# A change to a kernel

A Trainium2 kernel in raw Bass. Each change is traced through the code before it is run; then its result is given, and at the end why.

## The inputs

From the reference program:

~~~python
D_MODEL = 1024
BATCH = 1
SEQ = 256
DEPTH = 1
SB_WIDTH = D_MODEL // 2
SB_HEAD_DIM = 64
SB_HEADS = SB_WIDTH // SB_HEAD_DIM
SB_BLOCK = 128
HGRN_WIDTH = D_MODEL // 2
HGRN_HEAD_DIM = 128
HGRN_HEADS = HGRN_WIDTH // HGRN_HEAD_DIM
HGRN_CHUNK = 64
N_EXPERTS = 32
TOP_K = 4
D_FF = D_MODEL
SWIGLU_ALPHA = 1.702
SWIGLU_LIMIT = 7.0
EXPERT_BLOCK = 128
DEEPNORM_ALPHA = (2 * DEPTH) ** 0.25
DEEPNORM_BETA = (8 * DEPTH) ** -0.25
LN_EPS = 1e-5
RMS_EPS = 1e-6
IN_SPLITS = (SB_WIDTH, SB_WIDTH, SB_WIDTH, HGRN_WIDTH, HGRN_WIDTH, HGRN_WIDTH, HGRN_WIDTH, D_MODEL, D_MODEL)
IN_WIDTH = sum(IN_SPLITS)
D_CONV = D_MODEL
CONV_A_WIDTH = 3
EXPAND = 2
D_INNER = EXPAND * D_MODEL
HEAD_DIM = 64
N_HEADS = D_INNER // HEAD_DIM
N_GROUPS = 4
D_STATE = 128
SSD_CONV_WIDTH = 4
CHUNK = 128
D_XBC = D_INNER + 2 * N_GROUPS * D_STATE
D_FF_2 = 2816
FFN_CONV_WIDTH = 3
N_IN = 2 * D_MODEL + 3 * D_CONV + D_INNER + D_XBC + N_HEADS
EPS = 1e-5
DT_MIN = 1e-3
DT_MAX = 1e-1
def setup_inputs(seed=0):
    out = dict(first_inputs(seed))
    for name, value in second_inputs(seed + 1).items():
        if name != "x":
            out[name + "_2"] = value
    return out
def setup_inputs(seed=0):
    import zlib
    import numpy as np
    out = dict(_drawn_inputs(seed))
    spreads = {}
    factors = {'hgrn_lb_logits': 8.0,
     'hgrn_norm_g': 4.742,
     'router_b': 4.801,
     'expert_b_up': 8.0,
     'expert_b_down': 8.0,
     'ssd_conv_b_2': 4.252,
     'd_skip_2': 8.0,
     'ssd_norm_w_2': 5.812,
     'norm_ffn_w_2': 4.445,
     'ffn_conv_b_2': 6.36,
     'final_norm_w_2': 2.781}
    for name, (base, spread) in spreads.items():
        noise = np.random.default_rng([zlib.crc32(name.encode()), seed]).standard_normal(out[name].shape)
        drawn = base * np.exp(spread * noise) if base else spread * noise
        out[name] = __import__('jax').numpy.asarray(drawn.astype(out[name].dtype))
    for name, factor in factors.items():
        out[name] = (out[name] * factor).astype(out[name].dtype)
    return out
~~~

## The kernel

This version passes the check below. Parts that the changes do not touch are left out, as marked.

~~~python
from collections import namedtuple
from contextlib import ExitStack
import numpy as np
import concourse.bass as bass
from concourse import mybir
from concourse.alu_op_type import AluOpType as ALU
FP32 = mybir.dt.float32
F32R = mybir.dt.float32r
INT32 = mybir.dt.int32
ACT = mybir.ActivationFunctionType
LOG_EXP = "natural_log_exp_and_others"
AX = mybir.AxisListType
P = 128
T = 256
TT = T // P
D = 1024
KD = D // P
COLS = 256
RING = 3
SB_HEADS, SB_DIM = 8, 64
HG_HEADS, HG_DIM = 4, 128
N_EXPERTS, TOP_K, SLOTS = 32, 4, 64
EXPERT_UNITS, PLACES, ROUND = 6, 8, 4
# ... lines 24 to 29 stand in the diff
LN_EPS, HG_EPS, RMS_EPS = 1e-5, 1e-6, 1e-5
NEG = -1.0e30
HALVES = [64, 32, 16, 8, 4, 2, 1]
SHARED = ["identity", "strict_upper", "causal", "strict_lower", "ones", "mean512", "stack_iota"]
MIXER1 = ["neg_tri", "neg_diag", "neg_ones", "mean128"] + [f"level{h}" for h in HALVES]
def shape_constants():
    a, b = np.arange(P)[:, None], np.arange(P)[None, :]
    c = {
        "identity": a == b,
        "strict_upper": a < b,
        "causal": a <= b,
        "strict_lower": a > b,
        "ones": np.ones((P, P)),
        "mean512": np.full((P, P), 1.0 / 512),
        "stack_iota": np.where(b < 64, a % 64 == b, b - 64.0),
        "neg_tri": -1.0 * (a >= b),
        "neg_diag": np.where(a < b, 0.0, NEG),
        "neg_ones": -np.ones((P, P)),
        "mean128": np.full((P, P), 1.0 / 128),
    }
    for h in HALVES:
        position, block = np.where(b < 64, a, P - 1 - a), b % 64 // h
        c[f"level{h}"] = (position // (2 * h) == block) & (position % (2 * h) < h)
    return np.concatenate([np.asarray(c[n], np.float32) for n in SHARED + MIXER1], axis=1)
class Shared:
    pass
Programs = namedtuple("Programs", "sync gpsimd scalar vector tensor")
class Count:
    def __init__(self, eng, sem):
# ... lines 59 to 65 left out
class Stream:
    def __init__(self, s, sem, name, w_hi, w_lo):
        self.s, self.w_hi, self.w_lo = s, w_hi, w_lo
        self.full = s.raw_full[name]
# ... lines 70 to 72 left out
    def load(self, sp, q, s, src, kt, cols):
        n = 3 * q + s
        if not (isinstance(q, int) and q == 0):
            sp.wait_ge(self.lo_done, n - 2)
        dst = self.s.raw[:, s, 0:kt * cols].rearrange("p (k n) -> p k n", k=kt)
        sp.dma_start(dst, src).then_inc(self.full[s], 16)
    def hi(self, act, q, s, size, gemms=None):
        act.wait_ge(self.full[s], 16 * (q + 1))
        if gemms is not None:
            act.wait_ge(self.gemm_done, gemms)
        act.activation(self.w_hi[:, s, 0:size], self.s.raw[:, s, 0:size], ACT.Copy).then_inc(self.hi_done, 1)
    def lo(self, dve, q, s, size):
        dve.wait_ge(self.hi_done, 3 * q + s + 1)
        dve.tensor_tensor(self.w_lo[:, s, 0:size], self.s.raw[:, s, 0:size],
# ... lines 87 to 90 left out
class FrontStream:
    SLOTS = RING + 1
    def __init__(self, s, sem, w_hi, spare, spare_low):
        self.full, self.w_hi = s.raw_full["m1"], w_hi
        self.slots = [s.raw[:, i, :] for i in range(RING)] + [spare[:, :]]
        self.low_slots = [s.raw_low[:, i, :] for i in range(RING)] + [spare_low[:, :]]
        self.hi_done, self.lo_done, self.gemm_done = sem("m1_hi_done"), sem("m1_lo_done"), sem("m1_gemm_done")
    def raw(self, n):
        return self.slots[(n + 2) % self.SLOTS]
    def low(self, n):
        return self.low_slots[(n + 2) % self.SLOTS]
    def load(self, sp, n, src, kt, cols, gemms=None):
        if gemms is not None:
            sp.wait_ge(self.gemm_done, gemms)
        dst = self.raw(n)[:, 0:kt * cols].rearrange("p (k n) -> p k n", k=kt)
        sp.dma_start(dst, src).then_inc(self.full[n % self.SLOTS], 16)
    def hi(self, act, n, gemms=None):
        act.wait_ge(self.full[n % self.SLOTS], 16 * (n // self.SLOTS + 1))
        if gemms is not None:
            act.wait_ge(self.gemm_done, gemms)
        act.activation(self.w_hi[:, n % RING, :], self.raw(n), ACT.Copy).then_inc(self.hi_done, 1)
    def lo(self, dve, n):
        dve.wait_ge(self.hi_done, n + 1)
        dve.tensor_tensor(self.low(n), self.raw(n), self.w_hi[:, n % RING, :].bitcast(FP32), ALU.subtract).then_inc(self.lo_done, 1)
# ... lines 115 to 165 left out
def inverse_root(act, own, dst, tmp, src, scale, bias, signal):
    own.add(act.activation(tmp, src, ACT.Ln, scale=scale, bias=bias))
    own.wait()
    act.activation(dst, tmp, ACT.Exp, scale=-0.5).then_inc(signal, 1)
def mixer1(nc, A, s, out_dbg=None):
    with ExitStack() as ctx:
        def sb(name, shape, dt=FP32):
            return ctx.enter_context(nc.sbuf_tensor(name, shape, dt))
        sems = []
        def sem(name):
            sems.append(nc.alloc_semaphore(name))
# ... lines 177 to 201 left out
        alpha_identity, gate_t = sb("alpha_identity", [P, P]), sb("gate_t", [N_EXPERTS, T])
# ... lines 203 to 262 left out
        s.alpha_identity, s.gate_t, s.g_ready, s.first_h_ready = alpha_identity, gate_t, g_ready, h_ready
# ... lines 264 to 269 left out
        def load_slot(sp, n, src, kt, cols):
            st.load(sp, n, src, kt, cols, gemms_after[n - st.SLOTS] if n >= st.SLOTS else None)
        def sync(sp):
            sp.dma_start(s.con[:, 0, :], A["constants"][:, 0:P]).then_inc(identity_loaded, 16)
            for t in range(TT):
                sp.dma_start(s.h[:, t, :], A["x"][0, t * P:t * P + P, :]).then_inc(x_loaded[t], 16)
            w_in = A["w_in"][0].rearrange("(k p) n -> p k n", p=P)
            for n, (seg, c) in enumerate(order):
# ... lines 278 to 282 left out
                if n == RING - 1:
                    rest = A["constants"][:, P:len(SHARED) * P].rearrange("p (n c) -> p n c", c=P)
                    sp.dma_start(s.con[:, 1:len(SHARED), :], rest).then_inc(con_loaded, 16)
                if n == RING + 1:
                    sp.dma_start(con1[:, :, :], A["constants"][:, len(SHARED) * P:].rearrange("p (n c) -> p n c", c=P)).then_inc(con1_loaded, 16)
                    sp.wait_ge(rows_zero, 1)
                    for name, (tile, r, rows) in s.row_map.items():
                        src = A[name]
# ... lines 291 to 295 left out
                        sp.dma_start(s.rows[r:r + rows, tile, :], src).then_inc(rows_loaded, 16)
                    sp.dma_start(s.dskip[0:16, :], A["d_skip_2"][0].rearrange("(j c) -> j c", c=2)).then_inc(small_loaded, 16)
                    sp.dma_start(rw[:, :, :], A["router_w"][0].rearrange("(k p) n -> p k n", p=P)).then_inc(small_loaded, 16)
                    sp.dma_start(rb[:, :], A["router_b"][0].partition_broadcast(P)).then_inc(small_loaded, 16)
                    b_up = A["expert_b_up"][0].rearrange("e (c n) -> (e c) n", n=512)
                    sp.dma_start(s.bias_rows[:, :], b_up).then_inc(bias_loaded, 16)
                    sp.dma_start(s.b_down[:, :], A["expert_b_down"][0]).then_inc(bias_loaded, 16)
                for j, p in EXTRA.items():
                    if p in EXTRA_AT and n == EXTRA_AT[p]:
                        s.load_expert_unit(sp, j, EXTRA_EXPERT, p)
            branch_w = [(name, c) for name in ("w_branch_sb", "w_branch_hgrn") for c in range(2)]
            for u, (name, c) in enumerate(branch_w):
                w = A[name][0].rearrange("(k p) n -> p k n", p=P)
                if u == NB_UNITS - 1:
                    sp.wait_ge(lv_mm, 9)
                    s.load_expert_unit(sp, 3, 0)
                load_slot(sp, NW + u, w[:, :, 512 * c:512 * c + 512], 4, 512)
            def load_out(u):
                c, kh = u // 2, u % 2
                w = A["w_out"][0].rearrange("(k p) n -> p k n", p=P)
                load_slot(sp, NW + NB_UNITS + u, w[:, 4 * kh:4 * kh + 4, 512 * c:512 * c + 512], 4, 512)
            sp.wait_ge(o_mm, 2)
            s.load_expert_unit(sp, 2, 0)
            load_out(0)
            load_out(1)
            sp.wait_ge(hg_done, 4)
            s.load_expert_unit(sp, 1, 0)
            load_out(2)
            sp.wait_ge(hgr_out, 4)
            sp.dma_start(ln_g, A["ln1_g"][0].partition_broadcast(P)).then_inc(ln_loaded, 16)
            sp.dma_start(ln_b, A["ln1_b"][0].partition_broadcast(P)).then_inc(ln_loaded, 16)
            load_out(3)
            s.load_expert_unit(sp, 4, 0)
            sp.wait_ge(st.gemm_done, gemms_after[NW + NB_UNITS + 1])
# ... lines 330 to 335 stand in the diff
            sp.wait_ge(h_ready, 2)
            sp.wait_ge(lg_mm, 2)
            s.load_expert_unit(sp, 9, EXTRA_EXPERT, EXTRA[9])
        def gpsimd(pool):
            pool.memset(s.rows[:, :, :], 0.0).then_inc(rows_zero, 1)
            pool.wait_ge(tri_mm, 8)
            for t in range(TT):
                pool.memset(score[:, 2 * t, :, :], 0.0).then_inc(levels_zero, 1)
        def scalar(act):
            own = Count(act, act_own)
            for c in range(4):
                act.wait_ge(tr_done, c + 1)
                act.activation(x_hi[:, 2 * c:2 * c + 2, :].rearrange("p a t -> p (a t)"), s.bank[2 + c][:, :], ACT.Copy).then_inc(tr_hi, 1)
            act.wait_ge(st.full[0], 16)
            for i in range(2):
                act.activation(half_unit(w_hi[:, 0, :], i), half_unit(st.raw(0), i), ACT.Copy).then_inc((first_hi, st.hi_done)[i], 1)
            for n in range(1, RING):
                split_hi(act, n)
            def evac(n, dst, func, scale=1.0):
                act.wait_ge(st.gemm_done, gemms_after[n])
                act.activation(dst, s.bank[n % 2][:, :], func, scale=scale).then_inc(evacuated[n % 2], 1)
                split_hi(act, n + 3)
            def pair(t, c):
                return t[:, 2 * c:2 * c + 2, :].rearrange("p a t -> p (a t)")
            def z_copy(g):
                for h in range(4):
                    act.wait_ge(z_mm, 4 * g + h + 1)
                    if g == 1 and h == 0:
                        act.wait_ge(pv_mm, 1)
# ... lines 365 to 465 left out
        def vector(dve):
# ... lines 467 to 481 left out
            for i in range(2):
                dve.wait_ge((first_hi, st.hi_done)[i], 1)
                dve.tensor_tensor(half_unit(st.low(0), i), half_unit(st.raw(0), i), half_unit(w_hi[:, 0, :], i).bitcast(FP32),
# ... lines 485 to 498 left out
            def low(dst, bank, hi, ready, signal):
                dve.wait_ge(ready[0], ready[1])
                dve.tensor_tensor(dst, bank, hi.bitcast(FP32), ALU.subtract).then_inc(signal, 1)
# ... lines 502 to 507 left out
            dve.tensor_copy(s.rows[0:16, 0, :].rearrange("p (a c) -> p a c", a=2),
# ... lines 509 to 690 left out
            def first_slots(t):
# ... lines 692 to 695 left out
                dve.tensor_scalar(s.onehot[:, t, :], C("stack_iota")[:, SLOTS:P], s.slot[:, t, 0:1], None, op0=ALU.is_equal).then_inc(s.first_onehot, 1)
# ... lines 697 to 708 left out
            for b in range(1, PASSES):
                step(dve.tensor_scalar(cnt[:, 10 + b:11 + b], cnt[:, 10:11], float(SLOTS * b), float(N_EXPERTS), op0=ALU.is_gt, op1=ALU.mult))
            for t in range(TT):
                for b in range(1, PASSES):
                    step(dve.tensor_scalar(s.slot[:, t, N_EXPERTS * b:N_EXPERTS * b + N_EXPERTS], rt[:, t, 5, :], -1.0 - SLOTS * b, None, op0=ALU.add))
# ... lines 714 to 728 left out
            step(dve.tensor_scalar(s.n_steps[0:1, 4:5], cnt[0:1, 15:16], float(N_EXPERTS - ROUND), 1.0 / ROUND, op0=ALU.add, op1=ALU.mult))
            step(dve.tensor_scalar(s.n_steps[0:1, 5:6], cnt[0:1, 15:16], float(N_EXPERTS - 2 * ROUND), 1.0 / ROUND, op0=ALU.add, op1=ALU.mult))
            step(dve.tensor_scalar(s.n_steps[0:1, 2:3], cnt[0:1, 15:16], float(N_EXPERTS - 2 * ROUND), float(EXPERT_UNITS), op0=ALU.add, op1=ALU.mult))
            step(dve.tensor_scalar(s.n_steps[0:1, 1:2], cnt[0:1, 15:16], float(N_EXPERTS), 1.0 / ROUND, op0=ALU.add, op1=ALU.mult))
            dve.wait_ge(g_ready, 2)
            own.wait()
        def tensor(pe):
            def zero_products(n):
                for i in range(n):
                    pe.matmul(s.bank[7][:, 0:256], lhsT=s.rows[:, 0, :], rhs=s.rows[:, 1:3, :].rearrange("p n c -> p (n c)"), start=True, stop=True)
# ... lines 739 to 748 left out
            def gemm(n):
                st_w = st.w(n, KD, COLS)
                pe.wait_ge(st.lo_done, n + 1)
                seg, half = order[n]
                if seg in TOKEN_MAJOR:
                    rows_out(pe, s.bank[0:2], st.w(n, 4, 512), 4, lambda part, k: (x_hi, x_lo)[part][:, 4 * half + k, :],
                             half == 0, half == 1, token_first, st.gemm_done,
                             wait_tile=(lambda t: wait_bank(pe, n + t)) if half == 0 else None)
# ... lines 757 to 818 left out
            for i in range(3):
                pe.transpose(s.bank[6][:, P * i:P * i + P], s.rows[:, i, :], C("identity")).then_inc(tr_done, 1)
# ... lines 821 to 901 left out
            for gk in range(4):
                m = pe.transpose(s.bank[4][:, P * gk:P * gk + P], s.bias_rows[:, gk:512:4], C("identity"))
# ... lines 904 to 944 left out
            pe.wait_ge(rb_ready, 1)
            turned_rows(1)
            keep_clock(1, SPARE)
            router(1)
            pe.wait_ge(h_ready, 1)
            s.residual_row(pe, 0, 0)
            m0, m1 = rt[:, 0, 1, :], rt[:, 1, 1, :]
            pe.wait_ge(mask_ready, 1)
            pe.matmul(s.bank[0][:, 64:64 + N_EXPERTS], lhsT=C("strict_upper"), rhs=m0, start=True, stop=True).then_inc(pos_mm, 1)
            pe.matmul(s.bank[3][:, 0:N_EXPERTS], lhsT=C("ones"), rhs=m0, start=True, stop=False)
            s.residual_row(pe, 0, 1)
            pe.wait_ge(mask_ready, 2)
            pe.matmul(s.bank[1][:, 64:64 + N_EXPERTS], lhsT=C("ones"), rhs=m0, start=True, stop=False)
            pe.matmul(s.bank[1][:, 64:64 + N_EXPERTS], lhsT=C("strict_upper"), rhs=m1, start=False, stop=True).then_inc(pos_mm, 1)
            pe.matmul(s.bank[3][:, 0:N_EXPERTS], lhsT=C("ones"), rhs=m1, start=False, stop=True).then_inc(pos_mm, 1)
            pe.wait_ge(h_ready, 2)
            s.residual_row(pe, 1, 0)
        return Programs(sync, gpsimd, scalar, vector, tensor), sems
def experts(nc, A, s):
    UNITS = EXPERT_UNITS
    DVE_STEPS = 5 + 2 * 2
    with ExitStack() as ctx:
        def sb(name, shape, dt=FP32):
            return ctx.enter_context(nc.sbuf_tensor(name, shape, dt))
        sems = []
        def sem(name):
            sems.append(nc.alloc_semaphore(name))
            return sems[-1]
# ... lines 973 to 987 stand in the diff
        stats = top[:, 2 * D:2 * D + 24].rearrange("p (t c s) -> p t c s", t=TT, c=2)
        mv = top[:, 2 * D + 24:2 * D + 32].rearrange("p (t c) -> p t c", t=TT)
        (unit_mm, first_mm, up_out, turned, bank_t_read, glu_ready, tanh_ready, act_ready, onehot_ready,
         gather_mm, gather_out, scatter_mm, scatter_out, y_out, scattered, bias_now_ready, dve_own) = (sem(n) for n in (
            "unit_mm", "first_mm", "up_out", "turned", "bank_t_read", "glu_ready", "tanh_ready", "act_ready", "onehot_ready",
            "gather_mm", "gather_out", "scatter_mm", "scatter_out", "y_out", "scattered", "bias_now_ready", "m2_dve_own"))
        ln_loaded, ln_own, act_own, var_ready, ln_rstd = (sem(n) for n in ("ln2_loaded", "ln_own", "m2_act_own", "m2_var_ready", "m2_ln_rstd"))
        rows_out, gather_turned, scaled_ready = sem("rows_out"), sem("gather_turned"), sem("scaled_ready")
        first_x_mm, first_x_out = sem("first_x_mm"), sem("first_x_out")
        gate_mm, gate_out = sem("gate_mm"), sem("gate_out")
        h_ready = s.h_ready
        C = lambda name: s.con[:, SHARED.index(name), :]
        iota = C("stack_iota")[:, SLOTS:P]
        ACC = 4
        U, TB = (s.bank[0], s.bank[1]), (s.bank[2], s.bank[3])
        rows = (slice(0, SLOTS), slice(SLOTS, P))
        GATE_STEP = 1
        FIRST_PARTS = ((0, 2), (2, 4), (4, KD))
        first_banks = (s.bank[2], s.bank[7], s.bank[3])
        def n_steps(eng):
            return eng.value_load(s.n_steps[0:1, 0:1], min_val=N_EXPERTS, max_val=PASSES * N_EXPERTS)
        def n_rounds(eng):
            return eng.value_load(s.n_steps[0:1, 1:2], min_val=N_EXPERTS // ROUND, max_val=PASSES * N_EXPERTS // ROUND)
        def last_step(eng):
            return eng.value_load(s.n_steps[0:1, 3:4], min_val=N_EXPERTS - 1, max_val=PASSES * N_EXPERTS - 1)
        def last_round(eng):
            return eng.value_load(s.n_steps[0:1, 4:5], min_val=N_EXPERTS // ROUND - 1, max_val=PASSES * N_EXPERTS // ROUND - 1)
        def early_round(eng):
            return eng.value_load(s.n_steps[0:1, 5:6], min_val=N_EXPERTS // ROUND - 2, max_val=PASSES * N_EXPERTS // ROUND - 2)
        def first_sync(sp):
            for j in range(PLACES, PLACES + ROUND * UNITS):
                sp.wait_ge(unit_mm, j - PLACES + 1)
                load(sp, j, j // UNITS)
        def sync(sp):
            n = n_steps(sp)
            rounds = n_rounds(sp)
            def reload(q, j):
                sp.wait_ge(unit_mm, q * (ROUND * UNITS) + (ROUND * UNITS + j + 1))
                load(sp, PLACES + j, (q * ROUND + (ROUND + (PLACES + j) // UNITS)) % N_EXPERTS)
            with sp.Fori(0, rounds - 3) as q:
                for j in range(ROUND * UNITS):
                    reload(q, j)
            released = sp.value_load(s.n_steps[0:1, 2:3], min_val=(N_EXPERTS - 2 * ROUND) * UNITS, max_val=(PASSES * N_EXPERTS - 2 * ROUND) * UNITS)
# ... lines 1031 to 1045 stand in the diff
            pass
        def act_rows_copy(act, i):
            act.wait_ge(gather_mm, i)
            act.activation(g_rows[:, :], TB[0][:, :], ACT.Copy).then_inc(rows_out, 1)
        def act_gather_copy(act, i):
            act.wait_ge(gather_turned, i)
            act.activation(xg[:, :, :].rearrange("p (c q) n -> p q c n", c=2), TB[0][:, :].rearrange("p (q c n) -> p q c n", q=4, c=2),
                           ACT.Copy).then_inc(gather_out, 1)
        def act_step(act, i, last=False):
            act.wait_ge(first_mm, i + 1)
            act.activation(up_rows[:, 0, :], U[0][:, :], ACT.Copy).then_inc(up_out, 1)
            act.wait_ge(unit_mm, i * UNITS + 4)
            act.activation(up_rows[:, 1, :], U[1][:, :], ACT.Copy).then_inc(up_out, 1)
            for b in range(2):
                act.wait_ge(glu_ready, i * 2 + b + 1)
                act.activation(tanh[:, b, :, :], pre[:, b, :, 0, :], ACT.Tanh, scale=0.851).then_inc(tanh_ready, 1)
            if not last:
                act_rows_copy(act, i + 1)
            if isinstance(i, int) and i == GATE_STEP:
                act.wait_ge(gate_mm, 1)
                act.activation(s.gate_t[:, :], U[1][0:N_EXPERTS, 0:T], ACT.Copy).then_inc(gate_out, 1)
            act.wait_ge(scatter_mm, i + 1)
            act.activation(scatter[:, :], TB[1][:, 0:T], ACT.Copy).then_inc(scatter_out, 1)
            if not last:
                act_gather_copy(act, i + 1)
            act.wait_ge(unit_mm, i * UNITS + 6)
            act.activation(y_rows[:, :], U[0][:, :], ACT.Copy, scale=0.5).then_inc(y_out, 1)
        def first_scalar(act):
            for part, (k0, k1) in enumerate(FIRST_PARTS):
                act.wait_ge(first_x_mm, part + 1)
                act.activation(xg[:, k0:k1, :], first_banks[part][:, 0:SLOTS * (k1 - k0)].rearrange("p (k n) -> p k n", n=SLOTS),
                               ACT.Copy).then_inc(first_x_out, 1)
            for i in range(ROUND):
                act_step(act, i)
        def scalar(act):
            own = Count(act, act_own)
            last = last_step(act)
            with act.Fori(ROUND, last) as i:
# ... lines 1084 to 1090 left out
        def vector_steps(dve, steps):
# ... lines 1092 to 1095 left out
            def scaled_one_hot(t):
                return dve.tensor_scalar(scaled[:, t, :, :], iota.unsqueeze(1).to_broadcast([P, 2, SLOTS]), step_cols[:, 1, t:t + 1],
# ... lines 1098 to 1116 left out
            def step(i, last=False):
# ... lines 1118 to 1120 left out
                for b in range(2):
                    both = pre[:, b, :, :, :]
                    dve.wait_ge(turned, i * 2 + b + 1)
                    dve.tensor_tensor(both.rearrange("p g k n -> p (g k) n").rearrange("p a (h n) -> p a h n", h=2),
                                      TB[b][:, :].rearrange("p (a h n) -> p a h n", a=4, h=2),
                                      bias_now[:, :, 2 * b:2 * b + 2].unsqueeze(3).to_broadcast([P, 4, 2, SLOTS]), ALU.add).then_inc(bank_t_read, 1)
                    dve.wait_ge(bank_t_read, i * 2 + b + 1)
                    glu, lin = pre[:, b, :, 0, :], pre[:, b, :, 1, :]
                    dve.tensor_scalar(glu, glu, 7.0, None, op0=ALU.min).then_inc(glu_ready, 1)
                    dve.tensor_scalar(lin, lin, 7.0, -7.0, op0=ALU.min, op1=ALU.max).then_inc(dve_own, 1)
                for b in range(2):
                    glu, lin = pre[:, b, :, 0, :], pre[:, b, :, 1, :]
                    g = tanh[:, b, :, :]
# ... lines 1134 to 1136 left out
                    dve.scalar_tensor_tensor(out=act_t[:, b, :, :, :].rearrange("p g h n -> p g (h n)"), in0=lin, scalar=1.0, in1=g,
# ... lines 1138 to 1140 left out
            if steps is None:
                n = last_step(dve)
                with dve.Fori(ROUND, n) as i:
# ... lines 1144 to 1149 left out
        def first_vector(dve):
            dve.memset(y_rows[:, :], 0.0).then_inc(y_out, 1)
            vector_steps(dve, ROUND)
        def vector(dve):
# ... lines 1154 to 1156 left out
            for t in range(TT):
                dve.wait_ge(scattered, t + 1)
# ... lines 1159 to 1165 left out
        def tensor_steps(pe, first):
            def first_gather(part):
                k0, k1 = FIRST_PARTS[part]
                for k in range(k0, k1):
                    f = 256 * (k // 2) + k % 2
                    for t in range(TT):
                        m = pe.matmul(first_banks[part][:, SLOTS * (k - k0):SLOTS * (k - k0) + SLOTS], lhsT=s.h[:, t, f:256 * (k // 2) + 256:2],
                                      rhs=onehot[:, t, :], start=(t == 0), stop=(t == 1))
                m.then_inc(first_x_mm, 1)
            def gather(i):
                pe.wait_ge(onehot_ready, i)
                for t in range(TT):
                    for c in range(2):
                        m = pe.matmul(TB[0][rows[c], :], lhsT=onehot[:, t, :], rhs=s.h[:, t, 512 * c:512 * c + 512], start=(t == 0), stop=(t == 1))
                m.then_inc(gather_mm, 1)
            def turn_gather(i):
                pe.wait_ge(rows_out, i)
                for q in range(4):
                    first = 256 * (q // 2) + q % 2
                    m = pe.transpose(TB[0][:, P * q:P * q + P], g_rows[:, first:256 * (q // 2) + 256:2], C("identity"))
                m.then_inc(gather_turned, 1)
            def turn_scatter():
                for t in range(TT):
                    m = pe.transpose(TB[1][:, P * t:P * t + P], scaled[:, t, :, :].rearrange("p a n -> p (a n)"), C("identity"))
                m.then_inc(scatter_mm, 1)
            def scatter_rows(t):
                for c in range(2):
                    m = pe.matmul(s.bank[ACC + 2 * t + c][:, :], lhsT=scatter[rows[c], P * t:P * t + P], rhs=y_rows[rows[c], :],
                                  start=False, stop=True, skip_group_check=True)
                return m
            def unit_loaded(q, j, p, after):
                if p >= PLACES:
                    pe.wait_ge(full[p], 16)
                else:
                    skipped = [e for e in EXTRA if e % PLACES == p]
                    left_out = len(skipped) if after == 2 else sum(e < j for e in skipped) if after == 1 else 0
                    pe.wait_ge(full[p], (q * (ROUND * UNITS // PLACES) + (j // PLACES + 1 - left_out)) * 16)
            def up_part(j, p, b, first, last):
                u = j % UNITS
                w = places[p].rearrange("p (a n) -> p a n", a=2)
                for a in range(2):
                    for half in range(2):
                        c = 2 * b + half
                        m = pe.matmul(U[b][rows[half], :], lhsT=xg[:, 2 * u + a, :], rhs=w[:, a, 512 * c:512 * c + 512],
                                      start=(first and a == 0), stop=(last and a == 1))
                return m
            def turn(b):
# ... lines 1213 to 1224 stand in the diff
                pe.wait_ge(s.g_ready, 2)
                for t in range(TT):
                    m = pe.transpose(U[1][0:N_EXPERTS, P * t:P * t + P], s.gate[:, t, :], C("identity"))
                m.then_inc(gate_mm, 1)
            def output_bias():
                for t in range(TT):
                    for c in range(2):
                        pe.matmul(s.bank[ACC + 2 * t + c][:, :], lhsT=s.gate_t[:, P * t:P * t + P], rhs=s.b_down[:, 512 * c:512 * c + 512],
                                  start=False, stop=True, skip_group_check=True)
            def step(q, r, last=False, after=0):
                known = isinstance(q, int) and q == 0
                i = q * ROUND + r
                j = UNITS * r
                place = [EXTRA[j + u] if after == 1 and j + u in EXTRA else (j + u) % PLACES for u in range(UNITS)]
                if known and r == 0:
                    pe.wait_ge(first_x_out, 1)
                else:
                    pe.wait_ge(gather_out, i)
                if known and r == GATE_STEP + 1:
                    pe.wait_ge(gate_out, 1)
                unit_loaded(q, j, place[0], after)
                up_part(j, place[0], 1, True, False)
                pe.wait_ge(y_out, i + 1)
                up_part(j, place[0], 0, True, False).then_inc(unit_mm, 1)
                if known and r == 0:
                    pe.wait_ge(s.g_ready, 1)
                    first_gather(2)
                    pe.wait_ge(first_x_out, 2)
                for u in range(1, 3):
                    if known and r == 0 and u == 2:
                        pe.wait_ge(first_x_out, 3)
                    unit_loaded(q, j + u, place[u], after)
                    up_part(j + u, place[u], 0, False, False)
                    up_part(j + u, place[u], 1, False, False).then_inc(unit_mm, 1)
                unit_loaded(q, j + 3, place[3], after)
                up_part(j + 3, place[3], 0, False, True).then_inc(first_mm, 1)
                up_part(j + 3, place[3], 1, False, True).then_inc(unit_mm, 1)
                pe.wait_ge(up_out, i * 2 + 1)
                turn(0)
                pe.wait_ge(up_out, i * 2 + 2)
                turn(1)
                pe.wait_ge(bank_t_read, i * 2 + 1)
                if not last:
                    gather(i + 1)
                if known and r == 0:
                    s.residual_row(pe, 1, 1)
                else:
                    for t in range(TT):
                        scatter_rows(t)
                if known and r == GATE_STEP:
                    turn_gates()
                if known and r == GATE_STEP + 1:
                    output_bias()
                pe.wait_ge(scaled_ready, i + 1)
                pe.wait_ge(bank_t_read, i * 2 + 2)
                turn_scatter()
                if not last:
                    turn_gather(i + 1)
# ... lines 1283 to 1289 stand in the diff
                first_gather(0)
                first_gather(1)
                for r in range(ROUND):
                    step(0, r)
            else:
                n = n_steps(pe)
                early, last = early_round(pe), last_round(pe)
                with pe.Fori(1, early) as q:
                    for r in range(ROUND):
                        step(q, r)
                for r in range(ROUND):
                    step(early, r, False, 1)
                for r in range(ROUND):
                    step(last, r, r == ROUND - 1, 2)
                pe.wait_ge(y_out, n + 1)
                pe.wait_ge(scatter_out, n)
                for t in range(TT):
                    scatter_rows(t).then_inc(scattered, 1)
        def first_tensor(pe):
            tensor_steps(pe, True)
        def tensor(pe):
            tensor_steps(pe, False)
        return Programs(first_sync, first_gpsimd, first_scalar, first_vector, first_tensor), Programs(sync, gpsimd, scalar, vector, tensor)
def mixer2(nc, A, s):
    XBC_TAPS, A_TAPS, N_HEADS, N_GROUPS, ROWS = 4, 3, 32, 4, 14
    with ExitStack() as ctx:
        def sb(name, shape, dt=FP32):
            return ctx.enter_context(nc.sbuf_tensor(name, shape, dt))
        sems = []
        def sem(name):
            sems.append(nc.alloc_semaphore(name))
# ... lines 1321 to 1389 left out
        def load_step_widths(sp):
            sp.dma_start(w_dt[:, :, :], A["w_in_2"][0].rearrange("(k p) n -> p k n", p=P)[:, :, 10240:10272]).then_inc(par_loaded, 16)
            sp.dma_start(dt_bias[:, :], A["dt_bias_2"][0].partition_broadcast(P)).then_inc(par_loaded, 16)
            sp.dma_start(a_col[:, :], A["a_log_2"][0].partition_broadcast(P)).then_inc(par_loaded, 16)
        s.load_step_widths = load_step_widths
        def sync(sp):
            w_in = A["w_in_2"][0].rearrange("(k p) n -> p k n", p=P)
            def unit(n):
                if n in W_IN:
                    return w_in[:, :, W_IN[n]:W_IN[n] + COLS]
                if n < 32:
                    return A["w_a_out_2"][0].rearrange("(k p) n -> p k n", p=P)[:, :, COLS * (n - 28):COLS * (n - 27)]
                if n < 52:
                    cb, kh = S_OUT[n - 44]
                    return A["w_s_out_2"][0].rearrange("(a k p) n -> a p k n", p=P, k=KD)[kh, :, :, COLS * cb:COLS * cb + COLS]
                c, kh = O_OUT[n - 52]
                return A["w_o_2"][0].rearrange("(k p) n -> p k n", p=P)[:, 4 * kh:4 * kh + 4, 512 * c:512 * c + 512]
            for n in range(3, 52):
                st.load(sp, n // 3, n % 3, unit(n), KD, COLS)
            for n in range(52, N_UNITS):
                st.load(sp, n // 3, n % 3, unit(n), 4, 512)
# ... lines 1411 to 1434 left out
        def scalar(act):
# ... lines 1436 to 1461 left out
            def evac(n, dst, func, scale=1.0, signal=None):
                act.wait_ge(st.gemm_done, n + 1)
                act.activation(dst, s.bank[bank_of[n]][:, :], func, scale=scale).then_inc(signal or evac_sem[bank_of[n]], 1)
# ... lines 1465 to 1705 left out
        def tensor(pe):
# ... lines 1707 to 1747 left out
            def mean_squares(g):
                if g < N_GROUPS - 1:
                    parts = 2
                    pe.wait_ge(squares_added, g + 1)
                else:
                    parts = 4
                    pe.wait_ge(squared, 2 * g + 2)
                for i in range(parts):
                    m = pe.matmul(s.bank[7][:, 0:T], lhsT=C("mean512"), rhs=squares[i // 2][:, T * (i % 2):T * (i % 2) + T], start=(i == 0), stop=(i == parts - 1))
# ... lines 1757 to 1814 left out
def ffn(nc, A, s):
# ... lines 1816 to 1819 left out
    with ExitStack() as ctx:
        def sb(name, shape, dt=FP32):
            return ctx.enter_context(nc.sbuf_tensor(name, shape, dt))
        sems = []
        def sem(name):
            sems.append(nc.alloc_semaphore(name))
# ... lines 1826 to 1855 left out
        def half(x, t, c):
            return x[:, t, 512 * c:512 * c + 512]
        def square_half(act, own, i, t, c, done):
            act.wait_ge(done, 2 * c + t + 1)
            own.add(act.activation(squares_of_h[i], half(s.h, t, c), ACT.Square, accum_out=mv[:, TT * i + t, c:c + 1]))
# ... lines 1861 to 1868 left out
        def sync(sp):
            w_up = A["w_up_2"][0].rearrange("(k p) n -> p k n", p=P)
            w_down = A["w_down_2"][0].rearrange("(k p) n -> p k n", p=P)
            for n in range(N_UNITS):
                if n < UP_UNITS:
                    st.load(sp, (BASE + n) // 3, (BASE + n) % 3, w_up[:, :, COLS * n:COLS * n + COLS], KD, COLS)
                    if n == 6:
                        sp.wait_ge(s.h_done, 4)
                        sp.dma_start(fw[:, :], A["final_norm_w_2"].partition_broadcast(P)).then_inc(fw_loaded, 16)
                else:
                    c, k = DOWN[n - UP_UNITS]
                    st.load(sp, (BASE + n) // 3, (BASE + n) % 3, w_down[:, 4 * k:4 * k + DOWN_K[k], 512 * c:512 * c + 512], DOWN_K[k], 512)
# ... lines 1881 to 1883 left out
            sp.dma_start(s.out[0, P:T, 0:512], half(result, 1, 0)).then_inc(stored, 16)
            sp.wait_ge(out_ready, 2)
            sp.dma_start(s.out[0, P:T, 512:D], half(result, 1, 1)).then_inc(stored, 16)
# ... lines 1887 to 1889 left out
        def scalar(act):
# ... lines 1891 to 1920 left out
            for c in range(2):
                for t in range(TT):
                    square_half(act, own, 1, t, c, summed)
                    if c:
# ... lines 1925 to 1928 left out
                        else:
                            act.activation(half(result, 1, 1), half(result, 1, 1), ACT.Copy, scale=mv[:, TT + 1, 4:5]).then_inc(out_ready, 1)
        def vector(dve):
# ... lines 1932 to 1963 left out
            for n in range(UP_UNITS, N_UNITS):
                split_lo(dve, n + 3)
                c, k = DOWN[n - UP_UNITS]
                if k == len(DOWN_K) - 1:
                    if c == 0:
                        dve.wait_ge(fw_loaded, 16)
                    for t in range(TT):
# ... lines 1971 to 1974 left out
                        dve.tensor_tensor(half(s.h, t, c), half(s.h, t, c), s.bank[4 + 2 * c + t][:, :], ALU.add).then_inc(summed, 1)
                        dve.wait_ge(summed, 2 * c + t + 1)
                        dve.tensor_tensor(half(result, t, c), half(s.h, t, c), fw[:, 512 * c:512 * c + 512], ALU.mult).then_inc(weighted, 1)
            dve.wait_ge(r_ready, 2 * TT)
            dve.wait_ge(weighted, 4)
            dve.tensor_scalar(half(result, 1, 0), half(result, 1, 0), mv[:, TT + 1, 4:5], None, op0=ALU.mult).then_inc(last_scaled, 1)
# ... lines 1981 to 2013 left out
def whole_block(nc, A, out):
    with ExitStack() as ctx:
        def sb(name, shape, dt=FP32):
            return ctx.enter_context(nc.sbuf_tensor(name, shape, dt))
# ... lines 2018 to 2021 left out
        s.raw = sb("raw_weights", [P, RING, KD * COLS])
        s.h = sb("hidden", [P, TT, D])
        s.con = sb("shared_constants", [P, len(SHARED), P])
        s.rows, s.cols = sb("parameter_rows", [P, 3, P]), sb("parameter_cols", [P, 3, P])
        s.dskip = sb("d_skip_pairs", [16, 2])
        s.eps = sb("eps", [P, 4])
        s.eps_ln, s.eps_hg = s.eps[:, 0:1], s.eps[:, 1:2]
        s.gate = sb("expert_gates", [P, TT, N_EXPERTS])
        s.slot = sb("expert_slots", [P, TT, PASSES * N_EXPERTS + 1])
        s.n_steps = sb("n_steps", [1, 6], INT32)
        s.row_map = {"norm_mix_w_2": (0, 32, 8), "ssd_norm_w_2": (0, 40, 16), "conv_a_w_2": (0, 56, 24),
                     "ssd_conv_b_2": (0, 80, 24), "hgrn_lb_logits": (0, 104, 8), "hgrn_norm_g": (0, 112, 4),
                     "ssd_conv_w_2": (1, 0, 96), "norm_ffn_w_2": (2, 0, 8), "ffn_conv_w_2": (2, 8, 66),
                     "ffn_conv_b_2": (2, 74, 22), "ln1_b": (2, 96, 8)}
        def colrange(name, i, n):
            tile, r, _ = s.row_map[name]
            return s.cols[:, tile, r + i:r + i + n]
        s.colrange = colrange
        s.col = lambda name, i: colrange(name, i, 1)
        s.out = out
        s.raw_full = {name: [nc.alloc_semaphore(f"{name}_raw_full{i}") for i in range(n)] for name, n in (("m1", FrontStream.SLOTS), ("back", RING))}
        s.expert_full = [nc.alloc_semaphore(f"expert_place{p}_full") for p in range(PLACES + len(EXTRA))]
        def load_expert_unit(sp, j, e, p=None):
            p = j % PLACES if p is None else p
            u, place, full = j % EXPERT_UNITS, s.expert_places[p], s.expert_full[p]
            if u < 4:
                w = A["expert_w_up"][0].rearrange("e (u p a) n -> e u p (a n)", p=P, a=2)[bass.ds(e, 1), u, :, :]
                sp.dma_start(place, w.rearrange("o p n -> (o p) n")).then_inc(full, 16)
            else:
# ... lines 2051 to 2056 stand in the diff
            sp.dma_start(s.raw[:, i, :].rearrange("p (k n) -> p k n", k=KD), w).then_inc(s.raw_full["back"][i], 16)
        s.load_first = load_first
        def residual_row(pe, t, c):
            pe.matmul(s.bank[4 + 2 * t + c][:, :], lhsT=s.alpha_identity[:, :], rhs=s.h[:, t, 512 * c:512 * c + 512], start=True, stop=True)
        s.residual_row = residual_row
        with nc.sbuf_tensor("expert_weights", [P, 3, KD * 512], FP32) as s.expert_weights, \
                nc.sbuf_tensor("bias_rows", [P, 512], FP32) as s.bias_rows, \
                nc.sbuf_tensor("bias_t", [P, N_EXPERTS, 4, 4], FP32) as s.bias_t, \
                nc.sbuf_tensor("b_down", [N_EXPERTS, D], FP32) as s.b_down, \
                nc.sbuf_tensor("onehot", [P, TT, SLOTS], FP32) as s.onehot:
            s.expert_places = [s.raw[:, 0:2, :].rearrange("p a n -> p (a n)")] + [s.expert_weights[:, u, :] for u in range(3)]
            with nc.sbuf_tensor("expert_weights_late", [P, PLACES - 4, KD * 512], FP32) as late, \
                    nc.sbuf_tensor("front_tail_place", [P, FRONT_TAIL[0]], FP32), \
                    nc.sbuf_tensor("expert_weights_extra", [P, KD * 512], FP32) as extra, \
                    nc.sbuf_tensor("front_end_place", [P, FRONT_TAIL[1]], FP32), \
                    nc.sbuf_tensor("expert_weights_top", [P, KD * 512], FP32) as top, \
                    nc.sbuf_tensor("expert_weights_highest", [P, KD * 512], FP32) as highest:
                s.expert_places += [late[:, i, :] for i in range(PLACES - 4)] + [extra[:, :], top[:, :], highest[:, :]]
            s.first_onehot = nc.alloc_semaphore("first_onehot")
            first_programs, first_sems = mixer1(nc, A, s)
            s.h_ready = nc.alloc_semaphore("m2_h_ready")
            first_experts, expert_programs = experts(nc, A, s)
        with nc.Block() as block:
            @block.sync
            def _(sp):
                first_programs.sync(sp)
                first_experts.sync(sp)
            @block.gpsimd
# ... lines 2085 to 2102 left out
        s.back = Stream(s, nc.alloc_semaphore, "back", w_hi, w_lo)
        mixer_programs = mixer2(nc, A, s)
        ffn_programs = ffn(nc, A, s)
# ... lines 2106 to 2148 left out
~~~

## The check

Each version is built for the chip and then run in the instruction-level simulator with its race detector on. The run must end, and the outputs must be finite and agree with the reference within bounds. A version can fail by a data race, a semaphore race, a deadlock, NaN or inf, wrong values, a read of memory that it has not written, or a refusal by the build. The simulator fills memory that was never written with NaN and refuses most reads of bytes that still belong to an earlier tile.

## Change 1, to the kernel above

~~~diff
--- before.py
+++ after.py
@@ -24,6 +24,7 @@
 EXTRA = {8: PLACES + 1, 9: PLACES, 10: PLACES + 2}
 EXTRA_AT = {EXTRA[10]: 8, EXTRA[8]: 15}
 EXTRA_EXPERT = N_EXPERTS - 2 * ROUND + 1
+EXTRA_HALF = 11
 FRONT_TAIL = (2436, 1260)
 PASSES = T // SLOTS
 DEEPNORM_ALPHA = 2.0 ** 0.25
@@ -330,6 +331,7 @@
             s.load_expert_unit(sp, 0, 0)
             sp.wait_ge(st.gemm_done, gemms_after[NW + NB_UNITS + 2])
             s.load_expert_unit(sp, 6, 1)
+            s.load_expert_half(sp, EXTRA_HALF, EXTRA_EXPERT, 0, s.half_place, s.half_place_full)
             sp.wait_ge(st.gemm_done, gemms_after[NW + NB_UNITS + 3])
             s.load_expert_unit(sp, 5, 0)
             s.load_expert_unit(sp, 7, 1)
@@ -973,15 +975,16 @@
         sb("late_units_place", [P, PLACES - 4, KD * 512])
         bias_t = s.bias_t
         places, full, load = s.expert_places, s.expert_full, s.load_expert_unit
-        up_rows = s.raw[:, 2, 0:1024].rearrange("p (b n) -> p b n", b=2)
-        y_rows, g_rows = s.raw[:, 2, 1024:1536], s.raw[:, 2, 1536:2048]
+        y_rows = s.bias_rows
         xg = sb("x_gathered", [P, KD, SLOTS])
         pre, tanh = sb("pre_act", [P, 2, 2, 2, 2 * SLOTS]), sb("tanhs", [P, 2, 2, 2 * SLOTS])
+        up_rows = pre[:, :, :, :, :].rearrange("p b g k n -> p b (g k n)")
         onehot, scaled = s.onehot, sb("onehot_gated", [P, TT, 2, SLOTS])
         step_cols, bias_now = sb("step_cols", [P, 3, TT]), sb("bias_now", [P, 4, 4])
         sb("front_tail_left", [P, FRONT_TAIL[0] - 2326])
         sb("extra_unit_place", [P, KD * 512])
-        act_t = sb("activations", [P, 2, 2, 2, SLOTS])
+        act_t = tanh[:, :, :, :].rearrange("p b g (h n) -> p b g h n", h=2)
+        g_rows = sb("gathered_rows", [P, 512])
         scatter = sb("scatter", [P, T])
         top = places[EXTRA[8]]
         ln_gb = top[:, 0:2 * D].rearrange("p (a d) -> p a d", a=2)
@@ -1031,15 +1034,16 @@
             for j in range(PLACES, 2 * ROUND * UNITS):
                 if j not in EXTRA:
                     sp.wait_ge(unit_mm, released + (j - PLACES + 1))
-                    load(sp, j, N_EXPERTS - 2 * ROUND + j // UNITS)
+                    if j == EXTRA_HALF:
+                        s.load_expert_half(sp, j, EXTRA_EXPERT, 1, places[j % PLACES][:, 2048:4096], full[j % PLACES])
+                    else:
+                        load(sp, j, N_EXPERTS - 2 * ROUND + j // UNITS)
             sp.dma_start(ln_gb[:, 0, :], A["ln2_g"][0].partition_broadcast(P)).then_inc(ln_loaded, 16)
             sp.dma_start(ln_gb[:, 1, :], A["ln2_b"][0].partition_broadcast(P)).then_inc(ln_loaded, 16)
             s.load_step_widths(sp)
             sp.wait_ge(y_out, n)
-            for i in range(2):
+            for i in range(3):
                 s.load_first(sp, i)
-            sp.wait_ge(scattered, TT)
-            s.load_first(sp, 2)
         def first_gpsimd(pool):
             pass
         def gpsimd(pool):
@@ -1213,12 +1217,16 @@
                 for gk in range(4):
                     m = pe.transpose(TB[b][:, P * gk:P * gk + P], up_rows[:, b, gk:512:4], C("identity"))
                 m.then_inc(turned, 1)
-            def down_part(j, p, b):
+            def down_part(j, p, b, after):
                 w = places[p].rearrange("p (c g n) -> p c g n", c=2, g=2)
+                parts = [w[:, half, :, :] for half in range(2)]
+                if after == 1 and j == EXTRA_HALF:
+                    pe.wait_ge(s.half_place_full, 16)
+                    parts[0] = s.half_place.rearrange("p (g n) -> p g n", g=2)
                 for half in range(2):
                     for g in range(2):
                         for c in range(2):
-                            m = pe.matmul(U[0][rows[c], :], lhsT=act_t[:, b, g, half, :], rhs=w[:, half, g, 512 * c:512 * c + 512],
+                            m = pe.matmul(U[0][rows[c], :], lhsT=act_t[:, b, g, half, :], rhs=parts[half][:, g, 512 * c:512 * c + 512],
                                           start=(b + half + g == 0), stop=(b + half + g == 3))
                 m.then_inc(unit_mm, 1)
             def turn_gates():
@@ -1283,7 +1291,7 @@
                 for b in range(2):
                     unit_loaded(q, j + 4 + b, place[4 + b], after)
                     pe.wait_ge(act_ready, i * 2 + b + 1)
-                    down_part(j + 4 + b, place[4 + b], b)
+                    down_part(j + 4 + b, place[4 + b], b, after)
             if first:
                 pe.wait_ge(s.first_onehot, 2)
                 pe.wait_ge(s.first_h_ready, 2)
@@ -2051,6 +2059,11 @@
                 w = A["expert_w_down"][0].rearrange("e (c p g) n -> e p c (g n)", p=P, g=2)[bass.ds(e, 1), :, 2 * (u - 4):2 * (u - 4) + 2, :]
                 sp.dma_start(place.rearrange("p (c n) -> p c n", c=2), w.rearrange("o p c n -> (o p) c n")).then_inc(full, 16)
         s.load_expert_unit = load_expert_unit
+        def load_expert_half(sp, j, e, i, place, signal):
+            w = A["expert_w_down"][0].rearrange("e (c p g) n -> e c p (g n)", p=P, g=2)[e, 2 * (j % EXPERT_UNITS - 4) + i, :, :]
+            sp.dma_start(place, w).then_inc(signal, 16)
+        s.load_expert_half = load_expert_half
+        s.half_place, s.half_place_full = s.raw[:, 2, :], nc.alloc_semaphore("half_place_full")
         def load_first(sp, i):
             c0 = 2 * D + COLS * i
             w = A["w_in_2"][0].rearrange("(k p) n -> p k n", p=P)[:, :, c0:c0 + COLS]
~~~

### Trace

1. Hunks in order.
 - `EXTRA_HALF = 11`: a unit number.
 - mixer1 `sync`: one new DMA into `s.half_place`, signalling `s.half_place_full`.
 - `experts` buffers: `up_rows` becomes a view of `pre`; `y_rows` becomes `s.bias_rows`; `act_t` becomes a view of `tanh`; `g_rows` becomes a buffer of its own. All four leave their old storage (`raw[:, 2]`, or "activations").
 - `experts` `sync`: unit 11 loads only its second half into place 3; `load_first(2)` loses `sp.wait_ge(scattered, TT)`.
 - `down_part`: takes `after`; for unit 11 with `after == 1` it reads half 0 from `half_place`.
 - `whole_block`: `load_expert_half`, `half_place = s.raw[:, 2, :]`, one semaphore.

2. Shapes of the half load. `e (c p g) n -> e c p (g n)` with p=128, g=2 over 1024 rows gives c=4. For j=11, u = 11 % 6 = 5, so the index is 2*(5-4)+i = 2 or 3, the same two c blocks as `2 * (u - 4):2 * (u - 4) + 2` of the full load. The source is [128, 2048]. `raw[:, 2, :]` has KD*COLS = 2048 columns, and `places[3][:, 2048:4096]` is c=1 of the `(c g n)` layout. `EXTRA_EXPERT` = 32-8+1 = 25, and `N_EXPERTS - 2 * ROUND + 11 // 6` is also 25. The halves belong to the same expert and the right blocks.

3. Is `raw[:, 2]` free when the first half lands? `FrontStream.raw(n)` is slot `(n + 2) % 4`. The w_in width is 5632, or 22 * 256, and there are 22 units; with four branch units, NW + NB_UNITS = 26. Units 26, 27, 28, 29 use slots 0, 1, 2, spare. The load follows `sp.wait_ge(st.gemm_done, gemms_after[NW + NB_UNITS + 2])`, which is unit 28, the last in raw slot 2. A gemm waits `lo_done` n+1 and `lo` waits `hi_done`, so ACT's and DVE's reads of the raw slot precede the signal. No later front unit uses the slot. Whether hidden mixer1 lines borrow it as scratch cannot be seen; no printed line does.

4. Does the count of `full[3]` hold? The second-half DMA adds 16 to `full[j % PLACES]`, just as the replaced whole load did. Unit 11 is not in EXTRA, and EXTRA units 8, 9, 10 fall on places 0, 1, 2, so `left_out` for place 3 stays 0. Place 3 is overwritten after `unit_mm` released+4, that is after unit 3 finished; its next load, j=19, waits released+12, after unit 11. The first half sits on its own semaphore, incremented once and waited at 16. These are two separate waits with no shared increments.

5. Which `down_part` uses it? Step r=1 has j=6, and b=1 gives unit 11. In the early round `after` is 1, so `parts[0]` is `half_place` as [128, 2, 1024]; `parts[half][:, g, 512 * c:...]` matches the former slicing. With `after` 0 or 2 the whole place is read: ordinary reloads and the last round's j=35 load fill both halves. Closed.

6. `up_rows` over `pre`. `pre` is [P,2,2,2,128]; `(g k n)` is 512, giving [P,2,512]. In one step ACT writes `up_rows[:, b]`, PE waits `up_out` and transposes, then DVE waits `turned` i*2+b+1 before writing `pre[b]`. So the PE read precedes the overwrite. For the next trip, could ACT overwrite `pre` while DVE still reads `lin`? ACT waits `first_mm` i+2; PE sends it after step i's down parts, each behind `pe.wait_ge(act_ready, ...)`, for an operand produced from `lin`. For i=0 then 1: act_ready 2, down parts, first_mm 2, then the ACT write. `unit_mm` 6(i+1)+4 does the same for b=1. Ordered.

7. First write of `pre`. ACT now touches it earlier than DVE did. It lies in the front-tail region: 512+1024+512+256+6+16 = 2326, the constant in `front_tail_left`. Could mixer1's tail still use those bytes? `first_mm` 1 follows `pe.wait_ge(y_out, 1)`, and that increment is DVE's memset after mixer1's DVE program, ending in `g_ready` 2 and `own.wait()`. ACT and PE have finished their own mixer1 programs by then. The `y_out` wait closes the visible part.

8. `act_t` over `tanh`. The view [P,2,2,2,64] matches the old shape. `out=act_t[:, b...]` now equals `in1=g` element for element, so the write follows the read at identical addresses; this is not the partial overlap that the Trainium skill warns of in its VectorE page. Both are fp32 SBUF operands. Can the next ACT tanh overwrite what the down matmuls read? ACT waits `unit_mm` i*6+6 before copying y in step i, so both down parts are complete. In the loop the symbolic index yields the same relation.

9. `y_rows` over `bias_rows`. Its first writer is the DVE memset. Does PE still read the bias rows? Their transposes stand before the position matmuls in PE's program, and the position counts that DVE processes into `n_steps` come after. The Trainium skill states in its TensorE page that MATMULs start and complete in program order, so consuming those counts implies the transposes finished. The exact wait on `pos_mm` is left out, but the needed count tile comes from them. The buffer is [P,512], remains allocated while `experts` is built, and no printed experts line reads it as bias.

10. `g_rows`. 512 floats replace the 512 of "activations", in the same order position, so later addresses do not move and no space is added. Its ACT write follows `gather_mm`, itself after experts' DVE one-hot work; the read follows `rows_out`. The previous contents are not read before the write.

11. The removed `scattered` wait. It protected `y_rows` in slot 2, which now lives elsewhere. `sp.wait_ge(y_out, n)` means the memset plus n-1 steps, so through step n-2. Place 0 last serves unit 40, step 6 of the last eight, which is step n-2; slot 2 last serves unit 11, far earlier. All three loads are ordered after their slots' readers.

12. Does something else write `bias_rows` while `scatter_rows` still reads it? `load_step_widths` writes mixer2's `w_dt`, `dt_bias`, `a_col` before the experts end. Their addresses come from the left-out mixer2 allocation, which reuses the experts' memory. An overlap with `bias_rows`, formerly dead here, would now be a race; no printed line shows one. This remains the open risk.

13. Operands: DMA touches SBUF only, matmuls read fp32 SBUF and write the same banks, and U[0]'s start/stop pattern is unchanged.

14. Forecast: no printed line breaks the change. The riskiest new access is `up_rows` on `pre`, closed by `turned` within a step and by `act_ready` into `first_mm` across steps. If it fails, the likeliest cause is a data race on `bias_rows` from mixer2's early loads, or on hidden use of raw slot 2. A pass is the forecast.

Verdict before the run: it passes the check (chance of passing: 77 in 100).

### Result

The version passed the check. It also gave the right result on a Trainium2 chip.

## Why change 1 passed

A near version read memory that it had not written, or went out of bounds:

~~~text
RuntimeError: Attempt to read data for sbuf tensor alpha_identity (id: 51) accessed memory that's potentially conflicting with
  - gathered_rows (line 970, 
~~~

From that version to this one:

~~~diff
--- before.py
+++ after.py
@@ -976,5 +976,5 @@
         bias_t = s.bias_t
         places, full, load = s.expert_places, s.expert_full, s.load_expert_unit
-        y_rows, scatter = s.bias_rows, s.rows[:, 0:2, :].rearrange("p a n -> p (a n)")
+        y_rows = s.bias_rows
         xg = sb("x_gathered", [P, KD, SLOTS])
         pre, tanh = sb("pre_act", [P, 2, 2, 2, 2 * SLOTS]), sb("tanhs", [P, 2, 2, 2 * SLOTS])
@@ -984,6 +984,7 @@
         sb("front_tail_left", [P, FRONT_TAIL[0] - 2326])
         sb("extra_unit_place", [P, KD * 512])
-        act_t = sb("activations", [P, 2, 2, 2, SLOTS])
+        act_t = tanh[:, :, :, :].rearrange("p b g (h n) -> p b g h n", h=2)
         g_rows = sb("gathered_rows", [P, 512])
+        scatter = sb("scatter", [P, T])
         top = places[EXTRA[8]]
         ln_gb = top[:, 0:2 * D].rearrange("p (a d) -> p a d", a=2)
~~~

The tightest place is the space after `extra_unit_place`, because mixer1's `alpha_identity` is still read inside the experts: `s.residual_row(pe, 1, 1)` runs in step 0, after `gather(i + 1)`. `act_rows_copy(act, i + 1)` waits only for `gather_mm`, so ACT may fill `g_rows` before that matmul reads.

In the near version "activations" (512 floats) came before "gathered_rows", which therefore lay at floats 512 to 1024 of the tail; the message names it as conflicting with `alpha_identity`. Here `act_t = tanh[:, :, :, :].rearrange(...)` drops the separate buffer, so `g_rows` takes floats 0 to 512, where "activations" stood in the parent. `scatter` follows at 512 to 768, its old place. Its first write waits `scatter_mm` 1, which PE signals from `turn_scatter()` after the residual matmul; the Trainium skill's TensorE page says MATMULs complete in program order.

The exact address of `alpha_identity` is not printed, so its overlap with 512 to 1024 rests on the message. The rule is the checker's: it refuses most reads of bytes that another tile has taken over, this matmul's among them. The aliases on `pre` and `tanh` hold through `turned`, `act_ready`, `first_mm` and `unit_mm`, and the dropped `scattered` wait guarded a `y_rows` that has left slot 2. The chip run gave the right result too.

The trace in hindsight. The forecast was right. Steps 6, 8 and 11 decided it: the reused `pre` and `tanh` are ordered by `first_mm` and `unit_mm`, and the removed wait is no longer needed. Step 10 had the needed arithmetic, "512 floats replace the 512", but treated it only as unchanged addresses. It never asked which mixer1 tile is still read in the experts, and the late read of `alpha_identity` went unnamed.

Step 9 leans on the left-out `pos_mm` wait, and steps 3 and 12 leave open hidden scratch in slot 2 and mixer2's early loads over `bias_rows`. The passing run reported no such conflict; the left-out lines remain unread.

To carry over. When buffers are removed, merged or reordered in a phase that reuses an earlier phase's memory, recompute each later buffer's offset and check it against every earlier tile still read in the new phase, such as `alpha_identity` in `residual_row`. Compare the new tile's first write with that last read.
